# A change to a kernel

A Trainium2 kernel in raw Bass. Each change is traced through the code before it is run; then its result is given, and at the end why.

## The inputs

From the reference program:

~~~python
D_MODEL = 1024
BATCH = 1
SEQ = 512
DEPTH = 2
HEAD_DIM = 64
N_Q_HEADS = 12
N_KV_HEADS_A = 4
N_MEM_HEADS = 4
N_MEM = 256
MIX_WIDTH = (N_Q_HEADS + N_MEM_HEADS) * HEAD_DIM
W_IN_A = (N_Q_HEADS + 2 * N_KV_HEADS_A + N_MEM_HEADS) * HEAD_DIM
W_IN_B = (3 * N_Q_HEADS + N_MEM_HEADS) * HEAD_DIM
WINDOW = 128
BLOCK = 128
GRID_W = 64
NA_ROWS_MAX = 8
NA_COLS = 16
D_FF = -(-8 * D_MODEL // (3 * 256)) * 256
N_LAYERS_A = (DEPTH + 1) // 2
N_LAYERS_B = DEPTH // 2
EPS = 1e-6
NEG_INF = -1e30
N_META = 16
D_CONV = 512
CONV_A_WIDTH = 3
DN_HEADS = 4
DN_HEAD_DIM = 128
DN_DIM = DN_HEADS * DN_HEAD_DIM
DN_CONV_WIDTH = 4
DN_CHUNK = 64
D_MIX = D_CONV + DN_DIM
IN_DIM = 3 * D_CONV + 4 * DN_DIM + 2 * DN_HEADS
SWA_HEADS = 16
SWA_KV_HEADS = 4
SWA_HEAD_DIM = 64
SWA_WINDOW = 128
SWA_BLOCK = 128
D_FF_2 = 2816
FFN_CONV_WIDTH = 3
N_EVEN = (DEPTH + 1) // 2
N_ODD = DEPTH // 2
_drawn_inputs = setup_inputs
def setup_inputs(seed=0):
    out = dict(first_inputs(seed))
    for name, value in second_inputs(seed + 1).items():
        if name != "x":
            out[name + "_2"] = value
    return out
def setup_inputs(seed=0):
    import zlib
    import numpy as np
    out = dict(_drawn_inputs(seed))
    spreads = {}
    factors = {'norm_mix': 3.776,
     'norm_mem': 8.0,
     'sink_a': 78.351,
     'dn_norm_w_2': 3.446,
     'swa_q_norm_w_2': 8.0,
     'swa_k_norm_w_2': 8.0,
     'swa_sinks_2': 8.0}
    for name, (base, spread) in spreads.items():
        noise = np.random.default_rng([zlib.crc32(name.encode()), seed]).standard_normal(out[name].shape)
        drawn = base * np.exp(spread * noise) if base else spread * noise
        out[name] = __import__('jax').numpy.asarray(drawn.astype(out[name].dtype))
    for name, factor in factors.items():
        out[name] = (out[name] * factor).astype(out[name].dtype)
    return out
~~~

## The kernel

This version passes the check below. Parts that the changes do not touch are left out, as marked.

~~~python
import math
from contextlib import ExitStack, contextmanager
import concourse.bass as bass
from concourse import mybir
P = 128
D = 1024
DT = D // P
META = 16
SEQ = 512
TOK = META + SEQ
HALF = TOK // 2
MEM = 256
HD = 64
FF_T = 2816 // P
FF_G = 2
FF_J = FF_T // FF_G
UP, DOWN = DT, FF_J
EPS = 1e-6
NEG = -1e30
RING = 2
# ... lines 21 to 26 left out
ROWS, REACH = SEQ // GRID, 8
# ... lines 28 to 37 left out
class Stage:
    def __init__(self, kind, slab0, pair0, tile0, tn0, ffn0, col0, val0, h, blk=None, pre=None, post=None, to=None,
                 nf=None, nv=None, nt=None, blocks=None, bias=None, sink=None, qt=None, kt=None, group=None, y=None,
                 layer=None, conv=None, y2=None, what=None, n=None):
        self.kind, self.blk, self.layer = kind, blk, layer
        self.slab0, self.pair0 = slab0, pair0
        self.tile0, self.tn0, self.ffn0, self.col0, self.val0 = tile0, tn0, ffn0, col0, val0
        self.h, self.to, self.pre, self.post = h, to, pre, post
        self.nf, self.nv = nf, nv
        self.nt, self.blocks, self.bias, self.sink = nt, blocks, bias, sink
        self.qt, self.kt, self.group, self.y = qt, kt, group, y
        self.conv, self.y2, self.what, self.n = conv, y2, what, n
        self.queries = None
        self.mixed = False
        self.gate = self.used = blk
        self.by_cols = self.woven = False
        self.summed, self.summed0 = kind == "att" and sink is None, 0
# ... lines 55 to 57 left out
def plan():
# ... lines 59 to 62 left out
    def slabs(n, size):
        kinds.extend([size] * n)
        c["slab"] += n
# ... lines 66 to 73 left out
    def proj(nf, nv, blk):
        add("proj", nf=nf, nv=nv, blk=blk, pre=norms[-1])
        slabs(nf + nv, UP)
        c["val"] += nv
    def att(**kw):
        s = add("att", **kw)
        s.summed0 = sum(t.nt * len(t.blocks) for t in out if t.summed)
        c["pair"] += kw["nt"] * len(kw["blocks"])
        c["tile"] += kw["nt"]
    def tail(gain, blk, layer, conv, following, mixed=False, woven=False):
        up = norm(gain, blk)
        stays = mixed or woven
        if not stays:
            side[0] = 1 - side[0]
        add("out", blk=blk, y2=conv and layer == 0, post=up, to=side[0], h=side[0] if stays else 1 - side[0])
        out[-1].mixed, out[-1].woven = mixed, woven
        slabs(DT, UP)
        add("ffn", blk=blk, layer=layer, conv=conv, pre=up, post=following and norm(*following), to=side[0])
        for _ in range(FF_G):
            slabs(2 * FF_J, UP)
            slabs(DT, DOWN)
        c["ffn"] += 1
# ... lines 96 to 99 left out
    a_blocks = [dict(q=META + P * b, nq=P, keys=[(META + P * max(b - 1, 0), P * (min(b + 1, 3) - max(b - 1, 0) + 1))],
                     chunks=[(P * i, P, max(b - 1, 0) + i) for i in range(min(b + 1, 3) - max(b - 1, 0) + 1)],
                     bias=P if b == 0 else 0) for b in range(4)]
    n_blocks = [dict(q=META, nq=P, keys=[(META, EDGE)], chunks=[(SHIFT, P, 0), (0, SHIFT, 3)], bias=BAND)]
    for b in (1, 2):
        n_blocks.append(dict(q=META + P * b, nq=P, keys=[(META + P * b - SHIFT, BAND)],
                             chunks=[(0, P, b - 1), (P, P, b)], bias=0))
    n_blocks.append(dict(q=META + P * 3, nq=P, keys=[(TOK - EDGE, EDGE)], chunks=[(0, P, 2), (P, SHIFT, 4)],
                         bias=BAND + EDGE))
    m_blocks = [dict(q=META + P * b, nq=P, keys=[(0, MEM)], chunks=[(P * i, P, i) for i in range(2)], bias=0)
                for b in range(4)]
    s_blocks = [dict(q=0, nq=META, keys=[(P, META)], chunks=[(0, META, 4)], bias="meta"),
                dict(q=META, nq=P, keys=[(0, KEY_STEP)], chunks=[(0, P, 0), (P, META, 4)], bias="first")]
# ... lines 113 to 123 stand in the diff
    att(nt=2, blocks=m_blocks, bias=None, sink=None, qt=0, kt=0, group=1, y=6, layer=1)
    out[-1].woven = True
    slabs(2 * 2, UP)
    att(nt=6, blocks=n_blocks, bias="rpb", sink=None, qt=0, kt=6, group=1, y=0, layer=1)
    out[-1].by_cols = out[-1].woven = True
    slabs(2 * 4, UP)
    tail(4, 1, 1, False, (6, 2, True), woven=True)
# ... lines 131 to 142 left out
    att(nt=8, blocks=s_blocks, bias="band", sink=1, qt=0, kt=8, group=4, y=0, layer=3, pre=norms[-1])
# ... lines 144 to 152 left out
def delta_steps():
    tail = dict(pe=["vks", "kt", "vn", "o", "s"], dve=["res", "kd", "s1", "s"], act=["vn", "o"], pool=["ke", "qe"])
    at, seen = {}, {}
    def count(part, engine, c, name):
        seen[part, engine] = seen.get((part, engine), 0) + 1
        at[part, engine, c, name] = seen[part, engine]
    for c, (_, n) in enumerate(CHUNKS):
# ... lines 160 to 163 left out
        for part, engines in (("pre", pre), ("tail", tail)):
# ... lines 165 to 176 left out
def build(nc, d):
    f32, f32r = mybir.dt.float32, mybir.dt.float32r
    ALU, ACT, AX = mybir.AluOpType, mybir.ActivationFunctionType, mybir.AxisListType
    stages, kinds = plan()
    n_slabs = len(kinds)
    ctx = ExitStack()
    with ctx:
# ... lines 184 to 192 left out
        ident, ones, halves, tri = (cst[:, i * P:(i + 1) * P] for i in range(4))
# ... lines 194 to 212 left out
        rstd = sb("rstd", [P, TOK])
# ... lines 214 to 234 left out
        h_hi, h_lo, act_hi, act_lo, qk, val, y_sb = [], [], [], [], [], [], []
# ... lines 236 to 269 left out
        s_sb = small("s_sb", [P, 2, 2, 514], f32, 3584)
        p_t = small("p_t", [P, 2, 2, 4, P])
# ... lines 272 to 312 left out
        def bank(k):
            return ps[:, k * BANK:(k + 1) * BANK]
# ... lines 315 to 317 left out
        def acc(s, blk):
            v = ps[:, s * 2 * BANK:(s + 1) * 2 * BANK]
            if blk >= 2:
                return v.rearrange("p (c n) -> p c n", c=2)[:, :, 0:chunks(blk)[0][2]]
            return v[:, 0:chunks(blk)[0][2]]
        def halves_of(t, blk):
            return t.rearrange("p (c n) -> p c n", c=2) if blk >= 2 else t
        def in_cols(t):
            return t.rearrange("p (c r) -> p r c", r=ROWS)
        def in_rows(t):
            return t.rearrange("p (r c) -> p r c", r=ROWS)
# ... lines 329 to 335 left out
        def outputs(st):
            if st.woven:
                return yw_hi[st.h], yw_lo[st.h]
            return (ym_hi[st.h], ym_lo[st.h]) if st.mixed else (h_hi[st.h], h_lo[st.h])
        def columns(a, k, t0, n):
            return a[k][:, t0 - META:t0 - META + n] if isinstance(a, list) else a[:, k, t0:t0 + n]
# ... lines 342 to 355 left out
        def ring_tiles(st, t):
            at = 2 * (1 - t % 2)
            return ring[st.h][:, at, :], ring[st.h][:, at + 1, :]
# ... lines 359 to 365 left out
        acc_free = [sem(f"acc_free{s}") for s in range(RING)]
# ... lines 367 to 372 left out
        pt_done, pv_done, inv_ready, rec_ready = (sem(n) for n in ("pt_done", "pv_done", "inv_ready", "rec_ready"))
        pt_ready = [sem(f"pt_ready{h}") for h in range(2)]
        y_moved, y_ready, y_hi_ready, y_lo_ready = (sem(n) for n in ("y_moved", "y_ready", "y_hi_ready", "y_lo_ready"))
# ... lines 376 to 390 left out
        META_T, SEQ_T = slice(0, META), slice(META, TOK)
# ... lines 392 to 402 left out
        class Chunk:
# ... lines 404 to 416 left out
            def after(self, engine, part, maker, name):
                engine.wait_ge(d_sem[part, maker], dn_at[part, maker, self.c, name])
# ... lines 419 to 447 left out
            def back(self, k):
                if self.row:
                    return self.row[self.at - k] if self.at >= k else Pair(self.st, -1, 0)
                n = 2 * len(self.st.blocks)
                return Pair(self.st, self.g, self.pos - k) if self.pos >= k else Pair(self.st, self.g - 1, self.pos - k + n)
        def over_pairs(loop, st, body):
            def group(g):
# ... lines 455 to 467 left out
        def woven_row(a):
            row = []
            for st in (a, stages[stages.index(a) + 1]):
                for g in range(st.nt // 2):
                    row += [Pair(st, g, pos) for pos in range(2 * len(st.blocks))]
            for at, p in enumerate(row):
                p.row, p.at = row, at
            return row
# ... lines 476 to 481 stand in the diff
            return Pair(st, st.nt // 2 - 1, 2 * len(st.blocks) - 1)
        def counted(value):
            return not isinstance(value, int) or value >= 1
        block = ctx.enter_context(nc.Block())
        @block.sync
        def _(sp):
            sp.dma_start(raw[:, 0, 0:UP * P], d["slabs8"][0]).then_inc(raw_full[0], 16)
            sp.dma_start(vec[:, :], d["vectors"]).then_inc(mem_loaded, 16)
            sp.dma_start(mem_in[:, :, :], d["mem"].rearrange("(m p) t -> p m t", p=P)).then_inc(mem_loaded, 16)
            sp.dma_start(raw[:, 1, 0:UP * P], d["slabs8"][1]).then_inc(raw_full[1], 16)
# ... lines 492 to 502 left out
            def stream(upto):
                nonlocal at
                upto = min(upto, n_slabs)
                while at < upto:
                    size = kinds[at]
                    end = at
                    while end < upto and kinds[end] == size:
                        end += 2
                    src, first, q0 = d["slabs8" if size == UP else "slabs11"], seen[size], at // 2
                    with sp.Fori(0, (end - at) // 2) as i:
                        for s in range(RING):
                            load_slabs(i + q0, s, size, src, 2 * i + first + s)
                    seen[size] += end - at
                    at = end
# ... lines 517 to 530 left out
            for n, st in enumerate(stages):
                if st.kind == "even":
                    stream(st.slab0)
                    sp.wait_ge(y_lo_ready, st.pair0)
                    sp.dma_start(dn_cst[:, :], d["dn_consts"]).then_inc(loaded, 16)
                if st.kind == "proj":
# ... lines 537 to 539 left out
                    stream(st.slab0 + st.nf + st.nv + 2)
                if st.kind == "att" and st.woven:
                    if st.bias is None:
                        stream(st.slab0 + 6)
# ... lines 544 to 550 stand in the diff
                if st.kind == "att" and st.bias in ("alibi", "rpb"):
                    load_bias(st, 1)
                    for i in range(2, st.nt):
                        load_bias(st, i)
            stream(n_slabs)
            for m in range(DT):
                sp.wait_ge(acc_free[m % 2], (n_slabs - DT) // 2 + m // 2 + 1)
# ... lines 558 to 560 left out
        def _(pool):
            def split_lo(q, s, size, parts=(0, 1)):
                for n, (a, b) in enumerate(((0, size // 2), (size // 2, size))):
                    if n not in parts:
                        continue
                    pool.wait_ge(hi_done, 2 * (2 * q + s) + n + 1)
                    nc.gpsimd.tensor_tensor(w_lo[:, s, a * P:b * P], raw[:, s, a * P:b * P],
                                            w_hi[:, s, a * P:b * P].bitcast(f32), ALU.subtract).then_inc(lo_done, 1)
            at = 0
            def streamed(upto):
                nonlocal at
                at = upto
            def stream(upto):
                nonlocal at
                upto = min(upto, n_slabs)
                while at < upto:
                    size, end = kinds[at], at
                    while end < upto and kinds[end] == size:
                        end += 2
                    q0 = at // 2
                    with pool.Fori(0, (end - at) // 2) as i:
                        for s in range(RING):
                            split_lo(i + q0, s, size)
                    at = end
            def prepare(st):
# ... lines 586 to 605 left out
                def stage_k(i):
                    if st.mixed:
                        read_before(i, s_done)
                        at = i // st.group + st.kt
                        keys = qk[st.h][:, at, META:TOK].rearrange("p (b n) -> p b n", n=P)
# ... lines 611 to 613 left out
                        nc.gpsimd.tensor_copy(hi[:, :, 0:P], keys).then_inc(hi_staged, 1)
                        pool.wait_ge(hi_staged, 2 * (i + st.tile0) + 1)
                        nc.gpsimd.tensor_tensor(lo[:, :, P:KEY_STEP], meta, hi[:, :, P:KEY_STEP].bitcast(f32),
                                                ALU.subtract)
                        nc.gpsimd.tensor_tensor(lo[:, :, 0:P], keys, hi[:, :, 0:P].bitcast(f32), ALU.subtract)
                        return
# ... lines 620 to 626 stand in the diff
                def stage_v(i):
                    read_before(i, pv_done)
                    if st.bias is None:
                        src = mv[:, st.layer, :, bass.ds(i * P, P)]
# ... lines 631 to 653 left out
            def y_lo_of(st, i, b):
# ... lines 655 to 660 left out
                if st.woven:
                    to, rounded = out_block(st, 1, i, b), out_block(st, 0, i, b)
                else:
                    q = slice(c["q"], c["q"] + c["nq"])
                    hi, lo = outputs(st)
                    to, rounded = lo[:, st.y + i, q], hi[:, st.y + i, q]
                nc.gpsimd.tensor_tensor(to, y, rounded.bitcast(f32), ALU.subtract).then_inc(y_lo_ready, 1)
            def attend_woven(a):
                b = stages[stages.index(a) + 1]
                first, row = a.slab0 // 2, woven_row(a)
                chores = {a: prepare(a), b: prepare(b)}
                pool.wait_ge(acc_free[0], first)
                for n in (0, 1, 2):
                    chores[a][n](0)
                pool.wait_ge(acc_free[1], first)
                stream(a.slab0 + 2)
# ... lines 677 to 696 stand in the diff
                    y_lo_of(st, i, b)
                chores = prepare(st)
                if st.mixed:
                    pool.wait_ge(tn_out, st.tn0 - 2)
# ... lines 701 to 720 left out
                if nv:
                    for s in range(RING):
                        pool.wait_ge(acc_free[s], (st.slab0 - 2) // 2)
# ... lines 724 to 744 left out
            def gated_split(st, m):
                for s in range(RING):
                    pool.wait_ge(acc_free[s], st.slab0 // 2)
                nc.gpsimd.tensor_copy(h_hi[st.h][:, m, :], conv_y[:, m, :]).then_inc(gated_hi, 1)
# ... lines 749 to 751 left out
            def head_split(st):
                for j in range(4):
                    pool.wait_ge(head_hi, j + 1)
                    nc.gpsimd.tensor_tensor(h_lo[st.h][:, 4 + j, :], normed_o[:, j % 2, :],
                                            h_hi[st.h][:, 4 + j, :].bitcast(f32), ALU.subtract).then_inc(head_lo, 1)
# ... lines 757 to 814 left out
        def _(act):
            def split_hi(q, s, size=UP, parts=(0, 1)):
                if isinstance(q, int) and 2 * q + s >= n_slabs:
                    return
                act.wait_ge(raw_full[s], 16 * q + 16)
                if not (isinstance(q, int) and q == 0):
                    act.wait_ge(pe_done, 2 * q + s - 1)
                for n, (a, b) in enumerate(((0, size // 2), (size // 2, size))):
                    if n in parts:
                        nc.scalar.activation(w_hi[:, s, a * P:b * P], raw[:, s, a * P:b * P], ACT.Copy)\
                            .then_inc(hi_done, 1)
# ... lines 826 to 850 left out
            def split_and_round(q0, nm, to, size, last):
                for k in range(DT):
                    i, s = k // 2, k % 2
                    split_hi(q0 + 1 + i, s, size if i < DT // 2 - 1 else last)
                    act.wait_ge(acc_free[s], q0 + 1 + i)
                    round_tile(nm, x, h_hi[to], k)
                    square(nm, x, k)
            def root_mean(nm):
                act.wait_ge(ssq_done, nm.n + 1)
                if nm.dual:
# ... lines 861 to 863 left out
                    nc.scalar.activation(rstd_f[:, SEQ_T], rstd_f[:, SEQ_T], ACT.Exp, scale=-0.5).then_inc(f_root, 1)
# ... lines 865 to 868 left out
                    nc.scalar.activation(rstd[:, :], rstd[:, :], ACT.Exp, scale=-0.5).then_inc(f_rstd, 1)
# ... lines 870 to 874 left out
                nc.scalar.activation(rstd[:, t], rstd[:, t], ACT.Exp, scale=-0.5).then_inc(rstd_ready, 1)
# ... lines 876 to 882 left out
            def memkv(st):
# ... lines 884 to 891 left out
                for k in range(DT):
                    split_hi(1 + k // 2, k % 2)
                    if k == 0:
                        root_mean(st.pre)
                        act.wait_ge(loaded, 16 * N_LOADS)
# ... lines 897 to 907 stand in the diff
                    if st.summed:
                        nc.scalar.activation(s_h, src, ACT.Exp, bias=n_max[0:p.nq, p.slot, h:h + 1], scale=sign)\
                            .then_inc(p_ready, 1)
                        return
                    nc.scalar.activation(s_h, src, ACT.Exp, bias=n_max[0:p.nq, p.slot, h:h + 1], scale=sign,
                                         accum_out=p_sum[0:p.nq, p.slot, h:h + 1]).then_inc(p_ready, 1)
                def turned(p, h):
# ... lines 915 to 917 left out
                    if counted(p.count - 1):
                        act.wait_ge(pv_done, p.count - 1)
# ... lines 920 to 926 left out
                    last.then_inc(pt_ready[h], 1)
                def turned_both(p):
                    act.wait_ge(pt_done, 2 * p.count + 2)
                    act.wait_ge(pv_done, p.count - 1)
# ... lines 931 to 934 left out
                    nc.scalar.activation(p_t[0:META, p.slot, :, p.full, 0:p.nq],
                                         bank(6 + p.slot)[0:META, 2 * P:4 * P].rearrange("p (h n) -> p h n", h=2)[:, :, 0:p.nq],
                                         ACT.Copy).then_inc(pt_ready[0], 1)
# ... lines 938 to 941 left out
                def hidden(p):
                    if p.b == 4 and p.tile < MIXED:
                        w = Hidden(st, p.tile)
                        act.wait_ge(acc_free[w.s], w.q + 1)
                        nc.scalar.activation(head_sq[:, w.s, :], qk[st.h][:, w.tile, :], ACT.Square).then_inc(tn_sq, 1)
                    if p.b == 0 and 0 <= p.tile - 1 < MIXED:
# ... lines 948 to 950 left out
                        nc.scalar.activation(halves_of(head_root[:, w.s, :], 2), split_acc, ACT.Ln, scale=1.0 / HD,
                                             bias=eps_col).then_inc(tn_rt, 1)
                        act.wait_ge(tn_rt, w.tn + 1)
# ... lines 954 to 960 stand in the diff
                        act.wait_ge(pv_done, p.count - 1)
                    nc.scalar.activation(p_rec[0:p.nq, p.slot, :].rearrange("p (h n) -> p h n", h=2),
# ... lines 963 to 969 stand in the diff
                        act.wait_ge(y_lo_ready, p.count - 1)
                    nc.scalar.activation(y_of(st)[:, p.slot, 0:p.nq], bank(6 + p.slot)[:, 0:p.nq], ACT.Copy)\
                        .then_inc(y_moved, 1)
                def y_hi(p):
                    st = p.st
                    act.wait_ge(y_ready, p.count + 1)
                    y = y_of(st)[:, p.slot, 0:p.nq]
                    if st.by_cols:
                        y = in_cols(y)
                    if st.woven:
                        to = out_block(st, 0, p.tile, p.b)
                    else:
                        to = outputs(st)[0][:, st.y + p.tile, p.q]
                    nc.scalar.activation(to, y, ACT.Copy).then_inc(y_hi_ready, 1)
                def step(p):
# ... lines 985 to 999 left out
                    if p.back(3).exists:
                        y_hi(p.back(3))
                    if st.mixed:
# ... lines 1003 to 1017 stand in the diff
                        probs(p, 0)
# ... lines 1019 to 1031 stand in the diff
                    last = last_pair(st)
                if st.mixed:
                    turned_both(last)
                for h in range(0 if st.mixed else 2):
# ... lines 1036 to 1042 left out
            def ffn(st):
                g0 = st.ffn0 * FF_T
                t = span(st.used)
                for g in range(FF_G):
                    q0 = (st.slab0 + g * (2 * FF_J + DT)) // 2
                    def body(j, ahead):
# ... lines 1049 to 1055 left out
                        else:
                            act.wait_ge(acc_free[0], j + q0 + 1)
                        nc.scalar.activation(acc(2, st.used), acc(2, st.used), ACT.Silu).then_inc(silu_ready, 1)
                        split_hi(j + q0 + 1, 1, ahead)
                        act.wait_ge(acc_free[1], j + q0 + 1)
# ... lines 1061 to 1117 left out
            def heads_norm(st):
                _, _, scale = tn_segments(st)
# ... lines 1120 to 1160 left out
                    act.wait_ge(d_sem["tail", "act"], dn_at["tail", "act", len(CHUNKS) - 1, "o"])
# ... lines 1162 to 1176 left out
                def tail(k, i):
                    done = d_sem["tail", "act"]
                    if i == 2:
                        k.after(act, "tail", "pe", "vn")
                        nc.scalar.activation(v_new[0:k.n, :, :], quad(7, P)[0:k.n], ACT.Copy, scale=-1.0).then_inc(done, 1)
                    if i == 4:
                        k.after(act, "tail", "pe", "o")
                        nc.scalar.activation(qkv[:, 8:12, k.tok], quad(3, k.n), ACT.Copy).then_inc(done, 1)
# ... lines 1185 to 1236 left out
        def _(pe):
            def begin(q, s):
                pe.wait_ge(lo_done, 2 * (2 * q + s) + 1)
                if not isinstance(q, int) or q >= 1:
                    pe.wait_ge(acc_free[s], q)
# ... lines 1242 to 1332 left out
            def proj(st):
                if st.what == "qk":
                    proj_heads(st)
                    return
                hi, lo = h_hi[st.h], h_lo[st.h]
                q0, nv = st.slab0 // 2, st.nv // 2
                first_pair(st, st.blk, hi, lo, cols=False)
                for i in range(1, nv + 1):
                    for s in range(RING):
                        slab(q0 + i, s, st.blk, hi, lo)
                        turn_values(st, q0 + i - 1, i - 1, s)
                if st.nf > 2:
                    many(q0 + nv + 1, st.nf // 2 - 1, st.blk, hi, lo)
            def attend(st):
                def scores(p):
# ... lines 1348 to 1356 left out
                    col = 0
# ... lines 1358 to 1377 left out
                def turn_both(p):
# ... lines 1379 to 1381 left out
                    for j, (col, n, _) in enumerate(p.c["chunks"]):
                        for h in range(2):
                            if n == META:
                                to = bank(6 + p.slot)[0:META, (2 + h) * P:(2 + h) * P + p.nq]
                            else:
                                to = bank(3)[:, (2 * h + j) * P:(2 * h + j) * P + p.nq]
# ... lines 1388 to 1414 left out
                def values(p):
# ... lines 1416 to 1418 left out
                    if counted(p.count - 1):
                        pe.wait_ge(y_ready, p.count - 1)
                    cs = p.c["chunks"]
                    for h in range(1 if st.mixed or st.woven else 2):
                        pe.wait_ge(pt_ready[h], p.count + 1)
# ... lines 1424 to 1431 left out
                    if st.summed:
# ... lines 1433 to 1437 left out
                        last.then_inc(pv_done, 1)
                        return
                    pe.wait_ge(rec_ready, p.kept + 1)
                    nc.tensor.transpose(out[:, P:P + p.nq],
                                        p_rec[0:p.nq, p.slot, :],
# ... lines 1443 to 1484 stand in the diff
                    for p in row:
                        scores(p)
                        if p.back(2).exists:
                            transpose(p.back(2))
                        woven_part(p)
                        if p.back(3).exists:
                            values(p.back(3))
                    last = row[-1]
# ... lines 1493 to 1502 stand in the diff
                    if p.back(2).exists:
                        transpose(p.back(2))
                    if st.mixed:
# ... lines 1506 to 1508 left out
                for s in range(RING):
                    pe.wait_ge(acc_free[s], st.slab0 // 2)
# ... lines 1511 to 1558 left out
            def tile_norm(st):
                buf, segs, _ = tn_segments(st)
# ... lines 1561 to 1615 left out
                    n, done = k.n, d_sem["tail", "pe"]
# ... lines 1617 to 1703 left out
        def _(dve):
# ... lines 1705 to 1715 left out
            def wait(sem_, value):
                settle()
                dve.wait_ge(sem_, value)
            def stt(*a, **kw):
                settle()
                busy[0] = True
                return nc.vector.scalar_tensor_tensor(*a, **kw)
# ... lines 1723 to 1750 left out
            def ended(q, s):
                wait(pe_done, 2 * q + s + 1)
# ... lines 1753 to 1879 left out
            def attend(st):
# ... lines 1881 to 1883 left out
                        return bias_sb[:, p.tile_slot, h, c["bias"]:c["bias"] + p.n]
                    return {"meta": meta_mask, "first": first_mask, "band": band_mask}[c["bias"]]
                def scores(p):
# ... lines 1887 to 1891 left out
                    if st.bias is None:
# ... lines 1893 to 1900 left out
                        reduce(n_max[0:p.nq, p.slot, :], src, AX.X, ALU.max, negate=True).then_inc(max_ready, 2)
# ... lines 1902 to 1904 left out
                    if st.sink is not None:
                        sink = neg_sinks[st.sink][:, bass.ds(2 * p.tile, 2)].unsqueeze(2)
                        tt(s_sb[:, p.slot, :, 0:1], sink, sink, ALU.max)
                    wait(s_done, p.count + 1)
                    for h in range(2):
                        first = 3e38
                        if st.sink is not None:
                            first = neg_sinks[st.sink][0:p.nq, bass.ds(2 * p.tile + h, 1)]
                        add_least(s_sb[0:p.nq, p.slot, h, 1:1 + p.n], p.score(h)[0:p.nq, 0:p.n], bias(p, h),
# ... lines 1914 to 1920 stand in the diff
                        wait(rec_ready, p.kept - 1)
# ... lines 1922 to 1930 stand in the diff
                    wait(y_moved, p.kept + 1)
                    tt(y, y, bank(6 + p.slot)[:, P:P + p.nq], ALU.mult).then_inc(y_ready, 1)
                def step(p):
# ... lines 1934 to 1938 left out
                    if st.mixed and p.b == 3 and p.tile < MIXED:
                        w = Hidden(st, p.tile)
                        ended(w.q, w.s)
                        scaled(halves_of(qk[st.h][:, w.tile, :], 2), split_acc, st.pre).then_inc(acc_free[w.s], 1)
                    if st.mixed and p.b == 1 and 0 <= p.tile - 1 < MIXED:
                        w = Hidden(st, p.tile - 1)
                        wait(tn_r, w.tn + 1)
# ... lines 1946 to 1965 stand in the diff
                    last = row[-1]
                else:
                    for g in range(st.nt // 2):
                        for pos in range(2 * len(st.blocks)):
# ... lines 1970 to 1975 left out
            def residual(q0, blk, nm, to):
                def add(m, i, s):
                    ended(i + q0, s)
                    xm = halves_of(x[:, m, span(blk)], blk)
                    tt(xm, xm, acc(s, blk), ALU.add).then_inc(acc_free[s], 1)
# ... lines 1981 to 1990 left out
            def ffn(st):
# ... lines 1992 to 1996 left out
                for g in range(FF_G):
                    q0 = (st.slab0 + g * (2 * FF_J + DT)) // 2
                    def body(j):
                        done = j + st.ffn0 * FF_T + g * FF_J
                        ended(j + q0, 0)
                        if st.conv:
# ... lines 2003 to 2006 left out
                            scaled(halves_of(padded[:, 0, 3 + g_t.start:3 + g_t.stop], st.gate), acc(0, st.gate), st.pre,
                                   st.gate).then_inc(acc_free[0], 1)
                            ts(turned, shifted(2), w[2], None, ALU.mult)
                            stt(turned, shifted(1), w[1], turned, ALU.mult, ALU.add)
                            stt(turned, shifted(0), w[0], turned, ALU.mult, ALU.add).then_inc(gate_ready, 1)
                        else:
                            scaled(turned, acc(0, st.blk), st.pre).then_inc(acc_free[0], 1)
# ... lines 2014 to 2016 left out
                        tt(prod_ps, halves_of(gated[:, t], st.used), acc(1, st.used), ALU.mult)\
                            .then_inc(acc_free[1], 1)
# ... lines 2019 to 2151 left out
                def tail(k, i):
                    n, done = k.n, d_sem["tail", "dve"]
                    if i == 0:
                        after(k, "tail", "pe", "vks")
                        tt(res[0:n, :, :], quad(3, P)[0:n], per_token(beta[:, k.c, :][0:n], P), ALU.mult)\
                            .then_inc(done, 1)
                    if i == 2:
                        after(k, "tail", "pe", "kt")
                        tt(k_dec[0:n, :, :], quad(2, P)[0:n], per_token(k.elast[0:n, :], P), ALU.mult).then_inc(done, 1)
                    if i == 4:
                        after(k, "tail", "pe", "o")
                        tt(state[:, :, :], state[:, :, :], per_token(k.erow[:, :, n - 1], P), ALU.mult).then_inc(done, 1)
                    if i == 5:
                        after(k, "tail", "pe", "s")
                        tt(state[:, :, :], state[:, :, :], quad(2, P), ALU.add).then_inc(done, 1)
# ... lines 2167 to 2215 left out
def constants():
# ... lines 2217 to 2227 left out
    near = P // ROWS
    for b, first, n in ((1, near - REACH, BAND), (0, 0, EDGE), (3, GRID - EDGE // ROWS, EDGE)):
        col = b * near + np.arange(P)[:, None] // ROWS
        at = first + np.arange(n)[None, :] // ROWS
# ... lines 2232 to 2242 left out
def kernel(x, mem, norm_mix, norm_ffn, norm_mem, norm_final, w_in_a, sink_a, w_in_b, rpb_b, w_mem_kv, w_out,
# ... lines 2244 to 2252 left out
    def cols_of(w, order):
        return w.reshape(w.shape[0], -1, HD)[:, order].reshape(w.shape[0], -1)
    def slabs_of(w):
        return w.reshape(DT, P, -1, P).transpose(2, 1, 0, 3).reshape(-1, P, DT * P)
# ... lines 2257 to 2261 left out
    order0 = [h for pair in L0_PAIRS for h in pair]
    order3 = [h for pair in L3_PAIRS for h in pair]
    eight, eleven = [], []
    for layer in range(2):
        eight.append(slabs_of(w_mem_kv[layer]))
    def tail(w_o, up, down):
        eight.append(slabs_of(w_o))
        both, dn = ffn_slabs(up, down)
        for g in range(FF_G):
# ... lines 2271 to 2278 stand in the diff
    tail(w_out[1], w_gate_up[1], w_down[1])
    wm = mix_w_in_2[0]
    pairs = np.stack([slabs_of(wm[:, :512]), slabs_of(wm[:, 1024:1536])], 1).reshape(8, P, DT * P)
    eight += [slabs_of(wm[:, 1536:3584]), pairs, slabs_of(wm[:, 512:1024])]
    tail(mix_w_out_2[0], ffn_w_up_2[0], ffn_w_down_2[0])
    queries = slabs_of(cols_of(swa_wq_2[0], order3))
# ... lines 2285 to 2317 left out
~~~

## The check

Each version is built for the chip and then run in the instruction-level simulator with its race detector on. The run must end, and the outputs must be finite and agree with the reference within bounds. A version can fail by a data race, a semaphore race, a deadlock, NaN or inf, wrong values, a read of memory that it has not written, or a refusal by the build. The simulator fills memory that was never written with NaN and refuses most reads of bytes that still belong to an earlier tile. The race detector takes semaphore waits and drains, with what follows from them, as order. Queue order serves between TensorE's matmuls and transposes, except in the row-tile case below; on another engine it does not order a compute instruction's write after an earlier compute instruction's read, whatever the distance. It also counts as data races, when nothing orders them, two engines on one PSUM bank and 32-partition quadrant, reads included; two matmuls from different row tiles of one tiling mode into one bank and quadrant; and two Pool instructions in which different Q7 cores both read or both write the same 16 partitions, the cores being counted from each operand's start partition. A wait on an engine's compute instruction covers its earlier compute instructions. Most reads of SBUF or PSUM bytes last written under another tensor's name are refused, padding included.

## Change 1, to the kernel above

~~~diff
--- before.py
+++ after.py
@@ -113,11 +113,16 @@
     for b in range(1, 4):
         s_blocks.append(dict(q=META + P * b, nq=P, keys=[(KEY_STEP * (b - 1), P + KEY_STEP)],
                              chunks=[(0, P, b - 1), (KEY_STEP, P, b), (P, META, 4)], bias="band"))
-    proj(10, 2, 1)
-    out[-1].queries = (0, 1, 2, 4)
+    proj(2, 2, 1)
+    out[-1].queries = (0,)
+    out[-1].woven = True
+    att(nt=2, blocks=m_blocks, bias=None, sink=None, qt=0, kt=0, group=1, y=6, layer=0)
+    out[-1].woven = True
+    slabs(2 * 2, UP)
     att(nt=6, blocks=a_blocks, bias="alibi", sink=0, qt=0, kt=6, group=3, y=0, layer=0)
-    att(nt=2, blocks=m_blocks, bias=None, sink=None, qt=8, kt=0, group=1, y=6, layer=0)
-    tail(2, 1, 0, False, (3, 1))
+    out[-1].woven = True
+    slabs(4, UP)
+    tail(2, 1, 0, False, (3, 1), woven=True)
     proj(2, 6, 1)
     out[-1].queries = (0,)
     out[-1].by_cols = out[-1].woven = True
@@ -476,6 +481,29 @@
         def woven_rest(st):
             return st.kind == "att" and st.woven and st.bias is not None
         W_TILES = 6
+        OUT_FIRST = {24: [(0, 0)], 25: [(0, 1)], 26: [(0, 2)], 27: [(0, 6)], 28: [(0, 7)], 31: [(0, 3)]}
+        def woven_slab(a, p):
+            first, u, n = a.slab0 // 2, p.at // 4, p.at % 4
+            if u >= W_TILES:
+                return None
+            if u < 2 or not shares_keys(a):
+                return first + u, n // 2, range(n % 2 * DT // 2, (n % 2 + 1) * DT // 2), n // 2
+            return first + 2 + (u - 2) // 2, u % 2, range(n * DT // 4, (n + 1) * DT // 4), 0
+        def shares_keys(a):
+            return stages[stages.index(a) + 1].group > 1
+        def out_pair(a):
+            return a.slab0 // 2 + (4 if shares_keys(a) else W_TILES)
+        def woven_splits(a, p):
+            first, u, n = a.slab0 // 2, p.at // 4, p.at % 4
+            if n < 2:
+                if u == 1 or (u <= W_TILES and u and not shares_keys(a)):
+                    return [(first + u, 1, n)]
+                return [(out_pair(a), 1, n)] if u == W_TILES else []
+            if u >= W_TILES:
+                return []
+            if not shares_keys(a) or u == 0:
+                return [(first + u + 1, 0, n - 2)]
+            return [(first + 2 + (u - 1) // 2, 1 - u % 2, n - 2)]
         OUT_PARTS = {24: [(0, 0), (0, 1)], 25: [(0, 2)], 26: [(0, 6), (0, 7)], 27: [(1, 0), (1, 1)], 28: [(1, 2)],
                      29: [(1, 6)], 30: [(1, 7)], 31: [(0, 3)]}
         def last_pair(st):
@@ -544,7 +572,10 @@
                         load_bias(stages[n + 1], 1)
                         continue
                     for i in range(st.nt):
-                        stream(st.slab0 + 4 + 2 * i)
+                        if st.group == 1:
+                            stream(st.slab0 + 4 + 2 * i)
+                        elif i % 2 == 0:
+                            stream(st.slab0 + 4 + i)
                         if i + 2 < st.nt:
                             load_bias(st, i + 2)
                     continue
@@ -620,7 +651,7 @@
                     if st.bias is None:
                         src, kt = mk[:, st.layer, i, :], slice(0, MEM)
                     elif st.woven:
-                        src, kt = ring_tiles(st, i)[1], t
+                        src, kt = ring_tiles(st, i // st.group)[1], t
                     else:
                         src, kt = qk[st.h][:, i // st.group + st.kt, t], t
                     split(k_hi[:, i % 2, kt], k_lo[:, i % 2, kt], src, 2 * (i + st.tile0) + 2).then_inc(qk_staged, 1)
@@ -677,20 +708,21 @@
                 pool.wait_ge(val_kept, a.val0)
                 for p in row:
                     u, n = p.at // 4, p.at % 4
-                    if n < 2 and 1 <= u <= W_TILES:
-                        split_lo(first + u, 1, UP, (n,))
-                    if n >= 2 and u < W_TILES:
-                        split_lo(first + u + 1, 0, UP, (n - 2,))
+                    for q, s, part in woven_splits(a, p):
+                        split_lo(q, s, UP, (part,))
                     if p.at + 4 < len(row):
                         then = row[p.at + 4]
                         if then.st is b and n < 2:
-                            pool.wait_ge(acc_free[n], first + then.tile + 1)
+                            if then.tile < 2 or not shares_keys(a):
+                                pool.wait_ge(acc_free[n], first + then.tile + 1)
+                            elif n == 0:
+                                pool.wait_ge(acc_free[then.tile % 2], first + 2 + (then.tile - 2) // 2 + 1)
                         chores[then.st][n](then.tile)
                     if p.back(3).exists:
                         y_lo_of(p.back(3).st, p.back(3).tile, p.back(3).b)
                 for p in row[-3:]:
                     y_lo_of(p.st, p.tile, p.b)
-                streamed(2 * (first + W_TILES) + 2)
+                streamed(2 * out_pair(a) + 2)
             def attend(st, nxt, nv):
                 nb = len(st.blocks)
                 def y_lo(i, b):
@@ -897,11 +929,10 @@
                     round_tile(st.post, x, h_hi[st.h], k)
                     square(st.post, x, k)
             def attend(st):
-                off = 1 if st.sink is None else 0
                 def probs(p, h):
                     st = p.st
                     act.wait_ge(max_ready, 2 * p.count + h + 1)
-                    s_h = s_sb[0:p.nq, p.slot, h, off:p.n + 1]
+                    s_h = s_sb[0:p.nq, p.slot, h, (1 if st.sink is None else 0):p.n + 1]
                     src, sign = s_h, -1.0
                     if st.bias is None:
                         src, sign = p.score(h)[0:p.nq, 0:p.n], 1.0
@@ -954,7 +985,7 @@
                         nc.scalar.activation(head_root[:, w.s, :], head_root[:, w.s, :], ACT.Exp, scale=-0.5)\
                             .then_inc(tn_r, 1)
                 def spread(p):
-                    if st.summed:
+                    if p.st.summed:
                         return
                     act.wait_ge(inv_ready, p.kept + 1)
                     if counted(p.count - 1):
@@ -963,7 +994,7 @@
                                          p_inv[0:p.nq, p.slot, :].unsqueeze(2).to_broadcast([p.nq, 2, HD]),
                                          ACT.Copy).then_inc(rec_ready, 1)
                 def move_y(p):
-                    if st.summed:
+                    if p.st.summed:
                         return
                     act.wait_ge(pv_done, p.count + 1)
                     if counted(p.count - 1):
@@ -1003,15 +1034,21 @@
                         split_hidden(p)
                 def turned_woven(p):
                     act.wait_ge(pt_done, 2 * p.count + 2)
-                    act.wait_ge(pv_done, p.count - 1)
+                    if counted(p.count - 1):
+                        act.wait_ge(pv_done, p.count - 1)
+                    if p.st.sink is not None:
+                        n = len(p.c["chunks"])
+                        for h in range(2):
+                            last = nc.scalar.activation(
+                                p_t[:, p.slot, h, 0:n, :],
+                                bank(4 - 2 * h)[:, 0:n * P].rearrange("p (c n) -> p c n", n=P), ACT.Copy)
+                        last.then_inc(pt_ready[0], 1)
+                        return
                     nc.scalar.activation(p_t[:, p.slot, :, 0:2, :], bank(4).rearrange("p (h c n) -> p h c n", h=2, n=P),
                                          ACT.Copy).then_inc(pt_ready[0], 1)
                 def split_woven(p):
-                    first, u, n = st.slab0 // 2, p.at // 4, p.at % 4
-                    if n < 2 and 1 <= u <= W_TILES:
-                        split_hi(first + u, 1, UP, (n,))
-                    if n >= 2 and u < W_TILES:
-                        split_hi(first + u + 1, 0, UP, (n - 2,))
+                    for q, s, part in woven_splits(st, p):
+                        split_hi(q, s, UP, (part,))
                 if st.woven:
                     row = woven_row(st)
                     for p in row:
@@ -1019,13 +1056,21 @@
                         if p.back(1).exists:
                             turned_woven(p.back(1))
                         probs(p, 1)
+                        if p.back(1).exists:
+                            spread(p.back(1))
+                        if p.back(2).exists:
+                            move_y(p.back(2))
                         if p.back(3).exists:
                             y_hi(p.back(3))
                         split_woven(p)
                     last = row[-1]
                     turned_woven(last)
-                    for k in (2, 1, 0):
-                        y_hi(last.back(k))
+                    spread(last)
+                    move_y(last.back(1))
+                    y_hi(last.back(2))
+                    move_y(last)
+                    y_hi(last.back(1))
+                    y_hi(last)
                     return
                 else:
                     over_pairs(act.Fori, st, step)
@@ -1443,42 +1488,50 @@
                                         ident[0:p.nq, 0:p.nq]).then_inc(pv_done, 1)
                 def turn_woven(p):
                     pe.wait_ge(p_ready, 2 * p.count + 2)
-                    pe.wait_ge(pt_ready[0], p.count)
+                    if counted(p.count):
+                        pe.wait_ge(pt_ready[0], p.count)
+                    if p.st.sink is not None:
+                        pe.wait_ge(acc_free[1], st.slab0 // 2 + 2)
                     for j, (col, n, _) in enumerate(p.c["chunks"]):
                         for h in range(2):
-                            last = nc.tensor.transpose(bank(4)[0:n, (2 * h + j) * P:(2 * h + j + 1) * P],
-                                                       s_sb[0:p.nq, p.slot, h, 1 + col:1 + col + n], ident)
+                            if p.st.sink is not None:
+                                to = bank(4 - 2 * h)[0:n, j * P:(j + 1) * P]
+                            else:
+                                to = bank(4)[0:n, (2 * h + j) * P:(2 * h + j + 1) * P]
+                            last = nc.tensor.transpose(to, s_sb[0:p.nq, p.slot, h, 1 + col:1 + col + n], ident)
                     last.then_inc(pt_done, 2)
                 transpose = turn_woven if st.woven else turn_both if st.mixed else turn
-                def products(q, s, tiles, hi, lo, first, end):
+                def products(s, at, tiles, hi, lo, first, end):
                     for k in tiles:
                         for w, a in ((w_hi, hi), (w_hi, lo), (w_lo, hi)):
-                            last = nc.tensor.matmul(acc(s, 1), w[:, s, k * P:(k + 1) * P], columns(a, k, META, SEQ),
+                            last = nc.tensor.matmul(acc(at, 1), w[:, s, k * P:(k + 1) * P], columns(a, k, META, SEQ),
                                                     start=(k == first and w is w_hi and a is hi),
                                                     stop=(k == end and w is w_lo))
                     if tiles[-1] == end:
                         last.then_inc(pe_done, 1)
                 def out_parts(parts):
-                    q = st.slab0 // 2 + W_TILES
+                    q = out_pair(st)
                     near = stages[stages.index(st) + 1]
                     for s, k in parts:
                         if k == 0:
                             begin(q, s)
+                            pe.wait_ge(acc_free[1], q)
                         if k == DT - 2:
                             second_half(q, s)
                         pe.wait_ge(y_lo_ready, near.pair0 + 4 * (k + 1) if k < near.nt else st.pair0 + 4 * (k - near.nt + 1))
-                        products(q, s, [k], *outputs(st), 0, near.nt - 1)
+                        products(s, s, [k], *outputs(st), 0, near.nt - 1)
                 def woven_part(p):
-                    u, n = p.at // 4, p.at % 4
-                    if u >= W_TILES:
-                        out_parts(OUT_PARTS[p.at])
+                    if woven_slab(st, p) is None:
+                        out_parts((OUT_FIRST if shares_keys(st) else OUT_PARTS).get(p.at, []))
                         return
-                    q, s, half = st.slab0 // 2 + u, n // 2, n % 2
-                    if half:
+                    q, s, tiles, at = woven_slab(st, p)
+                    if tiles[0] == 0:
+                        begin(q, s)
+                        if s != at or (shares_keys(st) and p.at >= 8):
+                            pe.wait_ge(acc_free[1 - s], q + s)
+                    if tiles[0] == DT // 2:
                         second_half(q, s)
-                    else:
-                        begin(q, s)
-                    products(q, s, range(half * DT // 2, (half + 1) * DT // 2), h_hi[st.h], h_lo[st.h], 0, DT - 1)
+                    products(s, at, tiles, h_hi[st.h], h_lo[st.h], 0, DT - 1)
                 if st.woven:
                     pe.wait_ge(val_kept, st.val0)
                     row = woven_row(st)
@@ -1493,10 +1546,15 @@
                     transpose(last.back(1))
                     values(last.back(2))
                     transpose(last)
-                    out_parts([(1, 3)])
+                    if not shares_keys(st):
+                        out_parts([(1, 3)])
                     values(last.back(1))
                     values(last)
-                    out_parts([(0, 4), (1, 4), (0, 5), (1, 5)])
+                    if shares_keys(st):
+                        out_parts([(0, 4)] + [(1, k) for k in (0, 1, 2, 6, 7, 3)])
+                    else:
+                        out_parts([(0, 4)])
+                    out_parts([(1, 4), (0, 5), (1, 5)])
                     return
                 def step(p):
                     scores(p)
@@ -1914,7 +1972,7 @@
                                   -(HD ** -0.5) if st.bias == "band" else -1.0, first,
                                   n_max[0:p.nq, p.slot, h:h + 1]).then_inc(max_ready, 1)
                 def invert(p):
-                    if st.summed:
+                    if p.st.summed:
                         return
                     wait(p_ready, 2 * p.count + 2)
                     if counted(p.kept - 1):
@@ -1922,9 +1980,10 @@
                     recip(p_inv[0:p.nq, p.slot, :], p_sum[0:p.nq, p.slot, :]).then_inc(inv_ready, 1)
                 def normalise(p):
                     y = y_of(p.st)[:, p.slot, 0:p.nq]
-                    if st.summed:
+                    if p.st.summed:
                         wait(pv_done, p.count + 1)
-                        wait(y_lo_ready, p.count - 1)
+                        if counted(p.count - 1):
+                            wait(y_lo_ready, p.count - 1)
                         recip(p_rec[:, p.slot, 0:p.nq], bank(6 + p.slot)[:, P:P + p.nq])
                         tt(y, bank(6 + p.slot)[:, 0:p.nq], p_rec[:, p.slot, 0:p.nq], ALU.mult).then_inc(y_ready, 1)
                         return
@@ -1946,20 +2005,24 @@
                         tile = qk[st.h][:, w.tile, :]
                         stt(tile, tile, q_gain, head_root[:, w.s, :], ALU.mult, ALU.mult).then_inc(tn_out, 1)
                 def evict_woven(p):
-                    u, n = p.at // 4, p.at % 4
-                    if u >= W_TILES or n % 2 == 0:
+                    if woven_slab(st, p) is None or woven_slab(st, p)[2][-1] != DT - 1:
                         return
-                    s, near = n // 2, stages[stages.index(st) + 1]
-                    ended(st.slab0 // 2 + u, s)
+                    u, near = p.at // 4, stages[stages.index(st) + 1]
+                    q, s, _, at = woven_slab(st, p)
+                    key = u < 2 and s == 1 or s == 1 and not shares_keys(st)
+                    ended(q, s)
                     if u >= 1:
                         wait(qk_staged, near.tile0 + u - 1 if u >= 2 else near.tile0)
-                    to = in_cols(ring_tiles(st, u)[s])
-                    stt(to, in_rows(acc(s, 1)), 1.0 if s else HD ** -0.5, in_rows(rstd[:, SEQ_T]), ALU.mult, ALU.mult)\
-                        .then_inc(acc_free[s], 1)
+                    to, made, roots = ring_tiles(st, u)[key], acc(at, 1), rstd[:, SEQ_T]
+                    if near.by_cols:
+                        to, made, roots = in_cols(to), in_rows(made), in_rows(roots)
+                    stt(to, made, 1.0 if key else HD ** -0.5, roots, ALU.mult, ALU.mult).then_inc(acc_free[s], 1)
                 if st.woven:
                     row = woven_row(st)
                     for p in row:
                         scores(p)
+                        if p.back(1).exists:
+                            invert(p.back(1))
                         evict_woven(p)
                         if p.back(3).exists:
                             normalise(p.back(3))
@@ -2271,8 +2334,9 @@
             eight.append(both[g])
             eleven.append(dn[g])
     wa, wb = w_in_a[0], w_in_b[0]
-    eight += [slabs_of(wa[:, 1024:1280]), slabs_of(cols_of(wa[:, :768], order0)), slabs_of(wa[:, 768:1024]),
-              slabs_of(wa[:, 1280:])]
+    queries, keys = slabs_of(cols_of(wa[:, :768], order0)), slabs_of(wa[:, 768:1024])
+    eight += [slabs_of(wa[:, 1024:1280]), slabs_of(wa[:, 1280:]), np.stack([queries[:2], keys], 1).reshape(4, P, DT * P),
+              queries[2:]]
     tail(rows_of(w_out[0], order0), w_gate_up[0], w_down[0])
     q_and_k = np.stack([slabs_of(wb[:, :768]), slabs_of(wb[:, 768:1536])], 1).reshape(12, P, DT * P)
     eight += [slabs_of(wb[:, 1536:2304]), slabs_of(wb[:, 2304:]), q_and_k]
~~~

### Trace

1. Hunks in order.
- `plan`: layer 0 becomes a woven row. `proj(2, 2, 1)`, memory att (nt=2, 4 slabs), window att (nt=6, group 3, 4 slabs), woven tail.
- Helpers `OUT_FIRST`, `woven_slab`, `shares_keys`, `out_pair`, `woven_splits`.
- sync: `stream` targets by group. Pool: `stage_k` source tile `i // st.group`, lo splits, `acc_free` waits, `streamed`.
- ACT: `off` moved inside, `p.st.summed` tests, `turned_woven` with banks 4 and 2, `spread` and `move_y` added to the row and its tail.
- PE: `turn_woven` banks 4 and 2, `products(s, at, ...)`, `out_parts`, `woven_part`, tail order.
- DVE: `p.st.summed`, `counted`, `evict_woven`, `invert(p.back(1))` added.
- Host: slab order of layer 0.

2. Row numbers. The memory stage has 2 tiles by 4 blocks, so `at` 0..7. The window stage has 6 by 4, so 8..31. These are also the pair counts, as layer 0 is the first attention. `u = at // 4` and `W_TILES = 6`, so tiles are made at 0..23. `shares_keys` is true (group 3). With F = `a.slab0 // 2`, pairs F and F+1 are the memory stage's 4 slabs, F+2 and F+3 the window stage's 4, and `out_pair` is F+4. That agrees with `slabs`.

3. Slab order. Host: values (2), memory queries (2), q0,k0,q1,k1, then q2..q5. `woven_slab`: u=0 gives (F, s 0/1) = q0,k0; u=1 gives q1,k1; u=2 (F+2, 0)=q2; u=3 (F+2, 1)=q3; u=4 (F+3, 0)=q4; u=5 (F+3, 1)=q5. It closes.

4. Splits. u=0: n=0,1 none, n=2,3 give (F+1, 0). u=1: n=0,1 give (F+1, 1); n=2,3 give (F+2, 0). u=2: (F+2, 1). u=3: (F+3, 0). u=4: (F+3, 1). u=5: (F+4, 0). u=6, n=0,1: (F+4, 1). Each slab has both halves, in slab order, so the `hi_done` and `lo_done` numbers hold. At u=2, ACT's `split_hi(F+2, 1)` waits `pe_done` 2(F+2), which the end of u=1 gives.

5. Is the shared accumulator acc(0) protected? u=3 (s=1, at=0): `acc_free[0]` >= F+3, the eviction of u=2. u=4: `begin` waits `acc_free[0]` >= F+3, and the extra wait is `acc_free[1]` >= F+3, the eviction of u=3. u=5: `acc_free[0]` >= F+4. The out slab waits both at F+4. Closed.

6. Bank 2 as a transpose target. acc(1) starts at bank 2. The last tile made there is k1, at 6 and 7; `turn_woven` waits `acc_free[1]` >= F+2, its eviction. Later transposes wait `pt_ready[0]` >= count, raised after ACT's second copy. The out products into acc(1) begin after `values(last)`, which waited for the last `pt_ready`. The copies read up to 3*128 = 384 fp32 columns, within a bank. Closed.

7. Ring. Keys: u=0 writes slot 3, u=1 slot 1; `stage_k` reads `ring_tiles(i // 3)[1]`, slot 3 for tiles 0..2 and slot 1 for 3..5. Later evictions have `key` False and write slots 2 and 0 only. Closed.

8. Counters at the changeover. Memory pairs are summed; the window stage has `summed0 = 8`. Taking `kept` as count less `summed0` (its definition is left out), `kept` runs from 0 and matches `inv_ready`, `rec_ready` and `y_moved`, which only unsummed pairs raise.

9. Could the row lock up? ACT step p waits in `move_y(p-2)` for `pv_done` of p-2, raised in PE step p+1. That needs `rec_ready` of p-2 (ACT step p-1), `pt_ready` of p-2 (ACT step p-1) and `y_ready` of p-4 (DVE step p-1). The weights for PE step p+1 were split at step p-1 or before. No cycle appears in printed lines.

10. Who writes `p_rec`? Two writers, by kind of pair. Summed, on DVE in `normalise`: `recip(p_rec[:, p.slot, 0:p.nq], ...)`, then `tt(y, ..., p_rec[...])`. Unsummed, on ACT in `spread`: an activation into `p_rec[0:p.nq, p.slot, :]`. Slots alternate, so pairs 6 and 8 share one. Is ACT's write for pair 8 (window) ordered after DVE's write and read for pair 6 (memory)?

11. DVE step 9 runs `scores(9)`, `invert(8)`, `evict_woven`, then `normalise(6)`. ACT step 9 runs `probs(9,0)`, `turned_woven(8)`, `probs(9,1)`, `spread(8)`, `move_y(7)` (returns), `y_hi(6)`. `spread(8)` waits `inv_ready` >= 1, raised by `invert(8)`, which stands before `normalise(6)` in the DVE queue. It also waits `pv_done` >= 7, the PE's `values(6)`, the very event `normalise(6)` itself waits for. Neither covers `normalise(6)`. The ACT wait that would, `y_ready` >= 7 in `y_hi(6)`, comes after `spread(8)`.

12. Does an indirect path close it? ACT step 8 passed `y_hi(5)`: `y_ready` >= 6, so only pair 5. `turned_woven(8)` waits `pt_done` >= 18, from PE step 10, before `values(7)`. By then PE has done `values(6)`, which needed `y_ready` >= 5; `values(8)` with `y_ready` >= 7 comes at step 11. `probs(9,1)` needs `max_ready` 20, from DVE `scores(9)`, ahead of `normalise(6)`. PE's `scores(10)` has left-out waits; its natural needs (score space, staged queries and keys) are met by earlier DVE work. `move_y(7)` does nothing. No printed line orders the two.

13. Nor is it rare: pairs 7 and 9 repeat it in the other slot. `spread(9)` stands on `invert(9)`, which precedes `normalise(7)` in DVE step 10. The `pv_done` >= count-1 wait in `spread` protects only an earlier PE reader of `p_rec`; the earlier user here is DVE. The Trainium skill's architecture page says engines are independent processors and unsynchronised access to the same memory is a hazard.

14. The output side differs: `move_y(8)` waits `y_lo_ready` >= 7, after pair 6's y was read, and PE's reuse of bank 6 for pair 8 waits `y_ready` >= 7. Those close.

15. Weighing: slab order, splits, accumulator sharing, bank 2 and ring all close. The access left open is `p_rec` at the summed-to-unsummed changeover, DVE recip and read for pairs 6 and 7 against ACT spread for pairs 8 and 9, with no semaphore between. A race report is expected, ahead of any value comparison. The remaining doubt is the left-out waits.

Verdict before the run: it fails with a data race (chance of passing: 12 in 100).

### Result

The version failed with a data race.

~~~text
RaceCondition: Single-core race (core 0)
WRITE(p_rec_105) without proper synchronization with prior op READ(p_rec_105) which is DVE instruction #96, but this WRITE is only synchronized with DVE instructions through #94.
Prior Instruction I-15866 : DVE TensorTensor out=[dt.float32@y_sb_w0_61_set:[[256, 128], [1, 128]]] in=[dt.float32@ps_set+3072:[[4096, 128], [1, 128]], dt.float32@p_rec_105_set:[[256, 128], [1, 128]]] op=AluOpType.mult  update:S[y_ready]++1
Current Instruction I-2734 : ACT Activation wait:S[pv_done]>=7 out=[dt.float32@p_rec_105_set:[[256, 128], [1, 128]]] in=[dt.float32@p_inv_104_set:[[4, 128], [1, 2], [0, 64]], 0, 1, 0] func=ActivationFunctionType.Copy  update:S[rec_ready]++1
~~~

## Trying a fix

Steps 10 to 13 found this. DVE TensorTensor is `normalise(6)` reading `p_rec`; ACT Activation is `spread(8)`, waiting `pv_done` >= 7. DVE is synchronized only through #94, short of the read at #96. The added `spread` call lacks a wait for `y_ready` >= 7, and for pair 9, 8.

~~~diff
--- before.py
+++ after.py
@@ -989,4 +989,6 @@
                         return
                     act.wait_ge(inv_ready, p.kept + 1)
+                    if st.woven and p.back(2).st.summed:
+                        act.wait_ge(y_ready, p.count - 1)
                     if counted(p.count - 1):
                         act.wait_ge(pv_done, p.count - 1)
~~~

`y_ready` is raised by the `tt` that reads `p_rec`, so the count covers that read and the `recip` before it. Only `spread(8)` and `spread(9)` gain a wait. The DVE's `normalise(6)` needs `values(6)`, whose `pt_ready` came in ACT step 7, so no cycle appears; pair 7 goes alike. The main risk is a second fault hidden at the changeover, in the left-out score or value lines, which the first report stopped short of. Chance of passing: 75 in 100.

The patched version passed the check.

The run confirms that the added wait orders both `p_rec` pairings; no chip ran it. It cures the fault and gives up the overlap of `spread(8)` and `spread(9)` with `normalise(6)` and `normalise(7)`. Calling `y_hi(p.back(3))` before `spread(p.back(1))` should serve too, untested. "DVE is synchronized only through #94" is loose to the point of error: the ACT write is what is synchronized with DVE through #94.

## Why change 1 failed

The deciding rule, from the check, is that order between engines comes only from semaphore waits, drains and what follows from them. Before the change, layer 0 ran its two kinds of pair as separate stages, window first, and the woven row of layer 1 was all summed, so no row passed `p_rec` from DVE to ACT.

A chip is exposed too: the Trainium skill's architecture page calls unsynchronised access to one memory a real hazard.

The trace in hindsight. The forecast was right. Step 11 decided it: `invert(8)` precedes `normalise(6)`, and `pv_done` >= 7 is no later than the event DVE itself waits for. Step 12 recounts correctly: `pt_done` 18 comes from PE step 10, `values(6)` needed `y_ready` >= 5, and on PE `y_ready` >= 7 is first asked by `values(8)`. Step 8 assumed the left-out definition of `kept`, and step 12 leaned on left-out waits of PE's `scores(10)`; the result settles step 12. The second pairing in step 13, 7 with 9, is not named by the message; the patched version waits for `y_ready` >= 8 there, so it is closed. Its pass supports the closures in steps 3 to 9 and 14 as far as the simulator tests them.

To carry over. When two stages with different writers of one scratch buffer are merged into one software-pipelined row, check at the changeover that the new writer is ordered, by a wait of its own or by what follows from other waits, after the old engine's last read of that slot, and not only after the event that lets that read start.
